# A change to a kernel

A Trainium2 kernel in raw Bass. Each change is traced through the code before it is run; then its result is given, and at the end why.

## The inputs

From the reference program:

~~~python
D_MODEL = 1024
BATCH = 1
SEQ = 1024
DEPTH = 2
D_MIX = D_MODEL
HEAD_DIM = 64
D_M = D_MIX // 4
M_HEADS = D_M // HEAD_DIM
M_CHUNK = 64
D_A = D_MIX // 4
A_HEADS = D_A // HEAD_DIM
IDX_HEADS = 4
IDX_DIM = 64
TOPK_MAX = 256
Q_BLOCK = 128
D_S = D_MIX // 2
S_HEADS = D_S // HEAD_DIM
S_GROUPS = 2
S_STATE = 128
S_CONV = 4
S_CHUNK = 64
CONV_DIM = D_S + 2 * S_GROUPS * S_STATE
ROPE_THETA = 500000.0
ROPE_DIM = HEAD_DIM // 4
D_FF = -(-8 * D_MODEL // (3 * 256)) * 256
EPS = 1e-6
N_IN = (4 * D_M + 2 * M_HEADS) + (3 * D_A + IDX_HEADS * IDX_DIM + IDX_DIM + IDX_HEADS) + (D_S + CONV_DIM + S_HEADS)
kernel_name = "hymba_style_mlstm_dsa_ssd_hybrid"
_drawn_inputs = setup_inputs
def setup_inputs(seed: int = 0) -> dict:
    key = jax.random.key(seed)
    ks = jax.random.split(key, 18)
    f32 = jnp.float32
    nrm = lambda k, shape, s: jax.random.normal(k, shape, f32) * s
    x = jax.random.normal(ks[0], (BATCH, SEQ, D_MODEL), f32)
    positions = jnp.broadcast_to(jnp.arange(SEQ, dtype=jnp.int32), (BATCH, SEQ))
    norm_w = 1.0 + nrm(ks[1], (DEPTH, 4, D_MODEL), 0.02)
    w_in = nrm(ks[2], (DEPTH, D_MODEL, N_IN), D_MODEL ** -0.5)
    i_bias = nrm(ks[3], (DEPTH, M_HEADS), 0.1)
    f_bias = jax.random.uniform(ks[4], (DEPTH, M_HEADS), f32, 3.0, 6.0)
    mlstm_gate_bias = jnp.concatenate([i_bias, f_bias], axis=-1)
    mlstm_norm_w = 1.0 + nrm(ks[5], (DEPTH, D_M), 0.02)
    conv_w = nrm(ks[6], (DEPTH, S_CONV, CONV_DIM), S_CONV ** -0.5)
    conv_b = nrm(ks[7], (DEPTH, CONV_DIM), 0.02)
    dt0 = jnp.exp(jax.random.uniform(ks[8], (DEPTH, S_HEADS), f32, math.log(1e-3), math.log(1e-1)))
    dt_bias = dt0 + jnp.log(-jnp.expm1(-dt0))
    a_log = jnp.log(jax.random.uniform(ks[9], (DEPTH, S_HEADS), f32, 1.0, 16.0))
    d_skip = 1.0 + nrm(ks[10], (DEPTH, S_HEADS), 0.1)
    ssd_norm_w = 1.0 + nrm(ks[11], (DEPTH, D_S), 0.02)
    w_out = nrm(ks[12], (DEPTH, D_MIX, D_MODEL), D_MIX ** -0.5)
    w_gate = nrm(ks[13], (DEPTH, D_MODEL, D_FF), D_MODEL ** -0.5)
    w_up = nrm(ks[14], (DEPTH, D_MODEL, D_FF), D_MODEL ** -0.5)
    w_down = nrm(ks[15], (DEPTH, D_FF, D_MODEL), D_FF ** -0.5)
    return {"x": x, "positions": positions, "norm_w": norm_w, "w_in": w_in,
            "mlstm_gate_bias": mlstm_gate_bias, "mlstm_norm_w": mlstm_norm_w,
            "conv_w": conv_w, "conv_b": conv_b, "dt_bias": dt_bias, "a_log": a_log,
            "d_skip": d_skip, "ssd_norm_w": ssd_norm_w, "w_out": w_out,
            "w_gate": w_gate, "w_up": w_up, "w_down": w_down}
def setup_inputs(seed=0):
    import zlib
    import numpy as np
    out = dict(_drawn_inputs(seed))
    spreads = {}
    factors = {}
    for name, (base, spread) in spreads.items():
        noise = np.random.default_rng([zlib.crc32(name.encode()), seed]).standard_normal(out[name].shape)
        drawn = base * np.exp(spread * noise) if base else spread * noise
        out[name] = __import__('jax').numpy.asarray(drawn.astype(out[name].dtype))
    for name, factor in factors.items():
        out[name] = (out[name] * factor).astype(out[name].dtype)
    return out
~~~

## The kernel

This version passes the check below. Parts that the changes do not touch are left out, as marked.

~~~python
from contextlib import ExitStack
import numpy as np
import concourse.bass as bass
from concourse import mybir
F32 = mybir.dt.float32
F32R = mybir.dt.float32r
F16 = mybir.dt.float16
BF16 = mybir.dt.bfloat16
U8 = mybir.dt.uint8
I32 = mybir.dt.int32
ACT = mybir.ActivationFunctionType
ALU = mybir.AluOpType
AX = mybir.AxisListType
P = 128
D = 1024
S = 1024
DEPTH = 2
KT = D // P
NT = S // P
# ... lines 20 to 61 left out
        self.sem, self.per_layer = sem, per_layer
# ... lines 63 to 87 left out
def build(nc, x, positions, norm_w, w_in, gate_b, m_norm_w, conv_w, conv_b, dt_bias, a_log, d_skip, s_norm_w,
# ... lines 89 to 91 left out
    xmid = nc.dram_tensor("xmid_scratch", [S, D], F32).ap()
    ctx = ExitStack()
    with ctx:
# ... lines 95 to 97 left out
        def sig(name, per_layer):
            if name not in signals:
                signals[name] = Signal(ctx.enter_context(nc.semaphore(name)), per_layer)
            return signals[name]
# ... lines 102 to 121 left out
        raw = [at(RAW + 4 * KB * s, f"raw{s}", [P, D]) for s in range(2)]
        whi = [at(SPLIT + 4 * KB * s, f"whi{s}", [P, D], F32R) for s in range(2)]
        wlo = [at(SPLIT + 8 * KB + 4 * KB * s, f"wlo{s}", [P, D], F32R) for s in range(2)]
        wo_over = [at(SPLIT + 4 * KB * i, f"wo_raw{k}", [P, D]) for i, k in enumerate((0, 4, 1, 5))]
        xres = [at(SPLIT + 8 * KB * s, f"xres{s}", [P, D]) for s in range(2)]
        mixn = [at(SPLIT + 4 * KB + 8 * KB * s, f"mixn{s}", [P, D]) for s in range(2)]
        cst = at(CONST, "cst", [P, N_CONST - P])
        NROW = CONST + 10784
        nrow = [at(NROW + 4 * KB * s, f"nrow{s}", [P, D]) for s in range(2)]
# ... lines 131 to 135 left out
        def after(name, shape, dt=F32):
# ... lines 137 to 150 left out
        tap = [after(f"tap{k}", [P, S]) for k in range(4)]
        score = after("score", [P, sum(width)])
# ... lines 153 to 157 left out
        ik = after("ik", [P, S])
# ... lines 159 to 186 left out
        wohi = {k: after(f"wohi{k}", [P, D], F32R) for k in (2, 3)}
        wolo = {k: after(f"wolo{k}", [P, D], F32R) for k in (2, 3)}
        assert top[0] == DOWN0
        wo_raw6 = after("wo_raw6", [P, D])
        ROOM = [CHUNKS + 10 * KB * i for i in range(4)]
        PADS = [r + 8 * KB for r in ROOM]
        BEHIND = CHUNKS + 40 * KB
        for k, r in zip((0, 1, 4, 5, 6, 7), ROOM + [BEHIND, BEHIND + 8 * KB]):
            wohi[k] = at(r, f"wohi{k}", [P, D], F32R)
            wolo[k] = at(r + 4 * KB, f"wolo{k}", [P, D], F32R)
        QUADS = BEHIND + 16 * KB
        normed_q = [[at(QUADS, "normed00", [P, 4, HALF]), at(QUADS + 8 * KB, "normed01", [P, 4, HALF])],
                    [at(MIX, "normed10", [P, 4, HALF]), at(CONST, "normed11", [P, 4, HALF])]]
        RINGS = QUADS + 16 * KB
        form_at = [(0, 8 * KB), (16 * KB, 24 * KB), (ROOM[0], ROOM[1]), (ROOM[2], ROOM[3]), (KEEP, KEEP + 8 * KB),
                   (32 * KB, 40 * KB), (48 * KB, 56 * KB)]
        form_hi = [at(a, f"form_hi{i}", [P, 4, HALF], F32R) for i, (a, b) in enumerate(form_at)]
        form_lo = [at(b, f"form_lo{i}", [P, 4, HALF], F32R) for i, (a, b) in enumerate(form_at)]
        form_sum = [at(b, f"form_sum{i}", [P, 4, HALF]) for i, (a, b) in enumerate(form_at)]
        ring_at = [(PADS[0], PADS[1]), (PADS[2], PADS[3]), (RINGS, RINGS + 2 * KB), (NROW, NROW + 2 * KB),
                   (NROW + 4 * KB, NROW + 6 * KB), (MIX + 8 * KB, RINGS + 4 * KB)]
        ring_hi = [at(a, f"ring_hi{i}", [P, HALF], F32R) for i, (a, b) in enumerate(ring_at)]
        ring_lo = [at(b, f"ring_lo{i}", [P, HALF], F32R) for i, (a, b) in enumerate(ring_at)]
        ring_sum = [at(b, f"ring_sum{i}", [P, HALF]) for i, (a, b) in enumerate(ring_at)]
        ff_raw = [at(DOWN0, "ff_raw0", [P, 2 * D]), at(RAW, "ff_raw1", [P, 2 * D])]
        gate_t = at(SPLIT, "gate_t", [P, 2, S])
        up_t = at(SPLIT + 8 * KB, "up_t", [P, 2, S])
        hhi = at(BEHIND, "hhi", [P, 2, S], F32R)
        hlo = at(BEHIND + 8 * KB, "hlo", [P, 2, S], F32R)
        yacc = [at(p, f"yacc{t}", [P, D]) for t, p in enumerate(
            (CONST, CONST + 4 * KB, QUADS + 12 * KB, QUADS + 8 * KB, QUADS + 4 * KB, QUADS, MIX, MIX + 4 * KB))]
        resid = [at(ROOM[t // 2] + 4 * KB * (t % 2), f"resid{t}", [P, D])[:, :] for t in range(NT)]
        square = at(KEEP, "square", [P, D])
        nrow_e = [at(KEEP + 8 * KB + 4 * KB * s, f"nrow_e{s}", [P, D]) for s in range(2)]
        def hi_tile(t, k0, k1):
            return act_hi[t // 4][:, k0:k1, (t % 4) * P:(t % 4 + 1) * P]
        def lo_tile(t, k0, k1):
            return act_lo[t // 4][:, k0:k1, (t % 4) * P:(t % 4 + 1) * P]
        def const(k, n):
            return cst[:, k - P:k - P + n]
        const_in = sig("const_in", 0)
        rot_step = sig("rot_step", 0)
        rot_act = sig("rot_act", 0)
        ident_in = sig("ident_in", 0)
        cs_in = sig("cs_in", 32)
        cleared = sig("cleared", 4)
        n1_in = sig("n1_in", 16)
        bcol_in = sig("bcol_in", 16 * 3)
        par_in = sig("par_in", 16 * 7)
        sm_in = sig("sm_in", 16 * 4)
        xa_in = [sig(f"xa_in{s}", 16 * 2) for s in range(4)]
        a_stat = sig("a_stat", 3 * NT)
        a_xn = sig("a_xn", NT)
        a_hi = sig("a_hi", NT)
        raw_in = [sig("raw_in0", 16 * 14), sig("raw_in1", 16 * 16)]
        w_hi = sig("w_hi", N_PROJ)
        w_lo = sig("w_lo", N_PROJ)
        half_pj = sig("half_pj", 2 * N_PROJ)
        half_ev = sig("half_ev", 2 * N_PROJ)
        spilled = [sig(f"spilled{s}", 16 * 10) for s in range(2)]
        aux_names = [("norm", t) for t in range(NT)] + ["iw", "cw", ("rope", 0), "cum", ("rope", 1), "gbrow", ("rope", 2), "arow"]
        for _m, _n, _after in ((0, 10, ("rope", 3)), (10, 10, ("rope", 4)), (20, 12, ("av", 0))):
            aux_names += [("idx", _m + _i) for _i in range(_n)] + [_after]
        aux_names += ["mcol", ("av", 1), ("rope", 5), ("rope", 6)]
        aux_at = {name: i for i, name in enumerate(aux_names)}
        n_aux = len(aux_names)
        aux_full = [sig(f"aux_full{s}", (n_aux + 1 - s) // 2) for s in range(2)]
        aux_free = [sig(f"aux_free{s}", (n_aux + 1 - s) // 2) for s in range(2)]
        rows_v = sig("rows_v", 12)
        rows_a = sig("rows_a", 5)
        act_fin = sig("act_fin", 2)
        rope_v = sig("rope_v", 3 * 3)
        rope_p = sig("rope_p", 3 * 4)
        acc = sig("acc", NT * AH)
        masked = sig("masked", NT)
        selected = sig("selected", NT - 2)
        taps = sig("taps", 4 * 8)
        y_add = sig("y_add", 2 + NT * FB)
        e_x = sig("e_x", NT)
        e_out = [sig(f"e_out{s}", 16 * NT // 2) for s in range(2)]
        conv = sig("conv", 3 * 8)
        csilu = sig("csilu", 8)
        f_in = [sig("f_in0", 16 * (FB + FB // 2 + 1)), sig("f_in1", 16 * (FB + FB // 2))]
        f_sum = sig("f_sum", 5 * 2 * FB)
        f_hi = sig("f_hi", N_FORMS)
        f_lo = sig("f_lo", N_FORMS)
        f_done = sig("f_done", N_FORMS)
        def pair(raw_t):
            return raw_t[:, :].rearrange("p (k n) -> p k n", n=2 * P)
        def weight_part(raw_t, k_half, unit):
            return pair(raw_t)[:, 4 * k_half:4 * k_half + 4, unit * P:(unit + 1) * P]
        WEIGHT_SUM = {1: ((0, 1), (1, 1), ALU.subtract), 2: ((0, 0), (1, 1), ALU.add), 3: ((1, 0), (0, 0), ALU.subtract),
                      4: ((1, 0), (1, 1), ALU.add), 6: ((0, 0), (0, 1), ALU.add)}
        WEIGHT_PART = {0: (1, 1), 5: (0, 0)}
        TOKEN_SUM = {0: ((0, 0), (0, 1), ALU.add), 2: ((0, 0), (1, 1), ALU.add), 4: ((0, 1), (1, 1), ALU.subtract),
                     5: ((1, 0), (1, 1), ALU.add), 6: ((1, 0), (0, 0), ALU.subtract)}
        TOKEN_PART = {1: (0, 0), 3: (1, 1)}
        SUMMED = {1: 1, 2: 2, 3: 3, 4: 4, 6: 5}
# ... lines 285 to 288 left out
        def aux(name):
            i = aux_at[name]
            s = i % 2
            return s, i // 2, ps[:, 2 + 2 * s:4 + 2 * s, :].rearrange("p a b -> p (a b)")
# ... lines 293 to 347 left out
        def norm_stat(act, L, t, src, junk, s):
            act.activation(junk, src, ACT.Square, accum_out=small[:, s:s + 1]).then_inc(a_stat.sem, 1)
            act.wait_ge(*a_stat(L, 3 * t + 1))
            act.activation(small[:, s + 1:s + 2], small[:, s:s + 1], ACT.Ln, bias=EPS, scale=1.0 / D).then_inc(a_stat.sem, 1)
            act.wait_ge(*a_stat(L, 3 * t + 2))
            act.activation(small[:, s + 2:s + 3], small[:, s + 1:s + 2], ACT.Exp, scale=-0.5).then_inc(a_stat.sem, 1)
        def norm_hi(act, L, t):
            s, n, bank = aux(("norm", t))
            act.wait_ge(*aux_full[s](L, n + 1))
            act.activation(hi_tile(t, 0, KT), tiles(bank), ACT.Copy).then_inc(a_hi.sem, 1)
        def normalise(v, L, t, dst, src, s):
            v.wait_ge(*a_stat(L, 3 * t + 3))
            v.scalar_tensor_tensor(out=dst, in0=src, scalar=small[:, s + 2:s + 3], in1=(nrow_e if L else nrow)[1][:, :],
                                   op0=ALU.mult, op1=ALU.mult).then_inc(a_xn.sem, 1)
        def norm_lo(v, L, t):
            s, n, bank = aux(("norm", t))
            v.wait_ge(*a_hi(L, t + 1))
            v.tensor_tensor(lo_tile(t, 0, KT), tiles(bank), hi_tile(t, 0, KT).bitcast(F32), ALU.subtract).then_inc(aux_free[s].sem, 1)
        def layer(L):
            def copied(name):
                s, n, _ = aux(name)
                return aux_free[s](L, n + 1)
            def projected(u, half=1):
                return half_pj(L, u + 2 * half + 1 if u < 2 else 2 * u + half + 1)
            def evicted(u, half=1):
                return half_ev(L, u + 2 * half + 1 if u < 2 else 2 * u + half + 1)
            rope_tiles = [(U_IK, ik[:, :]), (U_IQ, iq[:, 0]), (U_IQ + 1, iq[:, 1]), (U_AK, ak[:, 0]), (U_AK + 1, ak[:, 1]),
                          (U_AQ, aq[:, 0]), (U_AQ + 1, aq[:, 1])]
            rope_of = {u: i for i, (u, _) in enumerate(rope_tiles)}
            dec_row = small[0:MH, 16:24]
            work = ties[:, :].bitcast(F32)
            gpre = work[:, 0:192].rearrange("p (c q r) -> p c q r", q=3, r=8)
            gexp, gone, glog = [work[:, 192 + 128 * i:320 + 128 * i].rearrange("p (c q r) -> p c q r", q=2, r=8) for i in range(3)]
            csrc = work[:, 576:672].rearrange("p (c r) -> p c r", r=12)
            gsrc = work[:, 672:960].rearrange("p (c r) -> p c r", r=36)
            mpl = work[0:MH, 960:976]
            start_row = aq[0:MH, 1, :]
            idx_of = lambda e: range(4 * (e // 3) + 2 * (e % 3) - 2, 4 * (e // 3) + 2 * (e % 3)) if e % 3 else range(0)
            heads = lambda a, n: a.rearrange("p (h n) -> p h n", n=n)
            lg, pt, oatt = [iq[:, 0], iq[:, 1]], [ik[:, :], smw[:, :, :].rearrange("p k n -> p (k n)")], [cosf[:, 0:AH * HD], cosf[:, AH * HD:2 * AH * HD]]
            mx, nb, sm_, rs = 32, 36, 40, 48
            N_PAIRS = NT * AH
            pair23 = ps[:, 2:4, :].rearrange("p a b -> p (a b)")
            by_token = spill.rearrange("j p t -> p j t")
            early_in = sig("early_in", 32)
            chunk_in = [sig(f"chunk_in{s}", 16 * len(range(s, NT, PLACES))) for s in range(PLACES)]
            c_clear = sig("c_clear", 4)
            c_qk = sig("c_qk", N_PAIRS)
            c_max = sig("c_max", N_PAIRS)
            c_bias = sig("c_bias", N_PAIRS)
            c_exp = sig("c_exp", N_PAIRS)
            c_turn = sig("c_turn", N_PAIRS)
            c_pt = sig("c_pt", N_PAIRS)
            c_pv = sig("c_pv", N_PAIRS)
            c_out = sig("c_out", 2 * NT)
            c_cat = sig("c_cat", NT)
            c_hi = sig("c_hi", NT)
            c_lo = sig("c_lo", NT - KEPT)
            c_kept = sig("c_kept", KEPT)
            dots = lambda m: pair23 if m >= 4 * AH else ps[:, 2 + m % 2, :]
            kept = lambda c: tiles(score[:, sbase[c]:sbase[c] + 2 * P] if c else sinf[:, HALF:HALF + 2 * P])
            x_in = out if L else x
            def cos_sin(engine):
                if L:
                    engine.wait_ge(*cs_in(L, 32))
                else:
                    engine.wait_ge(rot_act.sem, 2)
# ... lines 415 to 436 stand in the diff
                    parameters(sp, L)
                else:
                    s, n, _ = aux(("norm", 1))
                    sp.wait_ge(*aux_full[s](L, n + 1))
                    sp.dma_start(cst[:, :], table[:, P:]).then_inc(const_in.sem, 16)
                    sp.wait_ge(*f_lo(L - 1, N_FORMS))
                sp.dma_start(cwr[0:4, :], row(L, conv_w)[0]).then_inc(par_in.sem, 16)
                sp.dma_start(cwr[4:5, :], row(L, conv_b)).then_inc(par_in.sem, 16)
                sp.dma_start(cwr[5:8, :], row(L, conv_w)[0, 0:3]).then_inc(par_in.sem, 16)
                if L:
                    sp.wait_ge(*a_xn(L, NT))
                    sp.dma_start(cosf[:, :], rot[0]).then_inc(cs_in.sem, 16)
                    sp.dma_start(sinf[:, :], rot[1]).then_inc(cs_in.sem, 16)
                for u in range(3, N_PROJ):
                    sp.wait_ge(*w_lo(L, u - 1))
                    load_unit(sp, L, u)
                    if L == 0 and u == U_AQ:
                        sp.wait_ge(rot_act.sem, 2)
                        sp.wait_ge(rot_step.sem, 9)
                        sp.dma_start(rot[0], cosf[:, :]).then_inc(cs_in.sem, 16)
                        sp.dma_start(rot[1], sinf[:, :]).then_inc(cs_in.sem, 16)
                        sp.wait_ge(*cs_in(L, 32))
                    if u == U_MO:
                        sp.wait_ge(*csilu(L, 8))
                        for s in range(2):
                            sp.wait_ge(*spilled[s](L, 16 * 4))
                        sp.dma_start(wc[0][:, 0:W_Z, :], by_token[:, 0:W_Z, 0:P]).then_inc(early_in.sem, 16)
                for s in range(2):
                    sp.wait_ge(*spilled[s](L, 16 * 9))
                sp.dma_start(wc[0][:, W_Z:W_MV, :], by_token[:, W_Z:W_MV, 0:P]).then_inc(early_in.sem, 16)
                for s in range(2):
                    sp.wait_ge(*spilled[s](L, 16 * 10))
                sp.dma_start(wc[0][:, W_MV:NW, :], by_token[:, W_MV:NW, 0:P]).then_inc(chunk_in[0].sem, 16)
            def a_gpsimd(pool):
                if L == 0:
                    clear_columns(pool)
                    clear_small(pool)
                else:
                    for t in (2, 3):
                        s, n, _ = aux(("norm", t))
                        pool.wait_ge(*aux_full[s](L, n + 1))
                pool.memset(stage[0][:, 0:3], 0.0).then_inc(cleared.sem, 1)
                pool.memset(stage[1][:, 0:3], 0.0).then_inc(cleared.sem, 1)
                def lo(u):
                    pool.wait_ge(*w_hi(L, u + 1))
                    pool.tensor_tensor(wlo[u % 2][:, :], raw[u % 2][:, :], whi[u % 2][:, :].bitcast(F32), ALU.subtract)\
                        .then_inc(w_lo.sem, 1)
                def rotate(i):
# ... lines 485 to 491 left out
                    pool.tensor_tensor(tap[3][:, :], tap[3][:, :], sinf[:, :], ALU.mult).then_inc(rope_p.sem, 1)
                    pool.wait_ge(*rope_p(L, n + 2))
                    pool.tensor_tensor(dst, dst, tap[3][:, :], ALU.add).then_inc(rope_p.sem, 1)
                def conv_sum(j):
                    pool.wait_ge(*taps(L, 4 * j + 2))
                    pool.tensor_tensor(tap[0][:, :], tap[0][:, :], tap[1][:, :], ALU.add).then_inc(conv.sem, 1)
                    pool.wait_ge(*taps(L, 4 * j + 4))
                    pool.tensor_tensor(tap[2][:, :], tap[2][:, :], tap[3][:, :], ALU.add).then_inc(conv.sem, 1)
                    pool.wait_ge(*conv(L, 3 * j + 2))
                    pool.tensor_tensor(tap[0][:, :], tap[0][:, :], tap[2][:, :], ALU.add).then_inc(conv.sem, 1)
# ... lines 502 to 515 left out
            def a_scalar(act):
# ... lines 517 to 520 left out
                def evac(u, half):
# ... lines 522 to 527 left out
                    if half == 0:
# ... lines 529 to 531 left out
                        elif v in (U_AV, U_AV + 1):
                            s, n, _ = aux(("av", v - U_AV))
                            act.wait_ge(*aux_full[s](L, n + 1))
                        elif v >= U_XBC:
                            act.wait_ge(*spilled[v % 2](L, 16 * ((v - U_XBC) // 2 + 1)))
                    f = ACT.Copy
                    k = 1.0
                    if U_SZ <= u < U_SZ + 4:
                        f = ACT.Silu
                    if U_MO <= u < U_MO + 2:
                        f = ACT.Sigmoid
                    if U_MK <= u < U_MK + 2:
                        k = HD ** -0.5
                    act.wait_ge(*projected(u, half))
                    act.activation(stage[u % 2][:, 3 + half * HALF:3 + (half + 1) * HALF], ps[:, half, :], f, scale=k)\
                       .then_inc(half_ev.sem, 1)
                def rope_copy(i):
                    s, n, bank = aux(("rope", i))
                    act.wait_ge(*aux_full[s](L, n + 1))
                    if i >= 1:
                        act.wait_ge(*(rope_v(L, 3 * i) if i <= 3 else rope_p(L, 3 * (i - 3))))
                    act.activation(tap[3][:, :], bank, ACT.Copy).then_inc(aux_free[s].sem, 1)
                def columns(name, dst, src):
                    s, n, bank = aux(name)
                    act.wait_ge(*aux_full[s](L, n + 1))
                    act.activation(dst, src(bank), ACT.Copy).then_inc(aux_free[s].sem, 1)
                def spill_unit(u):
                    j = u - U_XBC
                    act.dma_start(spill[j], stage[u % 2][:, 3:]).then_inc(spilled[u % 2].sem, 16)
                def conv_silu(u):
                    act.wait_ge(*conv(L, 3 * (u - U_XBC) + 3))
                    act.activation(stage[u % 2][:, 3:], tap[0][:, :], ACT.Silu).then_inc(csilu.sem, 1)
                    act.wait_ge(*csilu(L, u - U_XBC + 1))
                    spill_unit(u)
                def conv_taps(u):
                    act.wait_ge(*evicted(u))
                    if u == U_XBC:
                        act.wait_ge(*copied("cw"))
                        act.wait_ge(*cleared(L, 4))
                        act.wait_ge(*rope_p(L, 12))
                        act.wait_ge(*acc(L, NT * AH))
                    for k in range(4):
                        act.activation(tap[k][:, :], stage[u % 2][:, k:k + S], ACT.Identity,
                                       bias=convc[:, u - U_XBC, 4:5] if k == 3 else 0.0,
                                       scale=convc[:, u - U_XBC, k:k + 1]).then_inc(taps.sem, 1)
                if L == 0:
                    act.preload_act_table_set("natural_log_exp_and_others")
                    for t in range(NT + 2):
                        if t < NT:
# ... lines 581 to 587 stand in the diff
                            first_hi(act, L, t // 2 - 2)
                def whole(u):
                    evac(u, 0)
                    evac(u, 1)
                    if u + 2 < N_PROJ:
                        hi(u + 2)
                def relu(m):
                    s, n, bank = aux(("idx", m))
                    w = width[m // AH]
                    act.wait_ge(*aux_full[s](L, n + 1))
                    if m >= 2:
                        act.wait_ge(*acc(L, m - 1))
                    act.activation(tap[m % 2][:, 0:w], bank[:, 0:w], ACT.Relu).then_inc(aux_free[s].sem, 1)
                def extras(v):
                    if v in rope_of and v > U_IQ + 1:
                        rope_copy(rope_of[v])
                    if v in (U_AV, U_AV + 1):
                        columns(("av", v - U_AV), avr[:, :, P * (v - U_AV):P * (v - U_AV + 1)], tiles)
                def exps(m):
                    c, h = divmod(m, AH)
                    act.wait_ge(*c_bias(L, m + 1))
                    if h == 0 and c >= 2:
                        act.wait_ge(*c_out(L, 2 * (c - 2) + 1))
                    act.activation(lg[m % 2][:, 0:width[c]], lg[m % 2][:, 0:width[c]], ACT.Exp,
                                   bias=small[:, nb + m % 2:nb + m % 2 + 1], scale=HD ** -0.5,
                                   accum_out=small[:, sm_ + AH * (c % 2) + h:sm_ + AH * (c % 2) + h + 1]).then_inc(c_exp.sem, 1)
                def turned_out(m):
                    act.wait_ge(*c_turn(L, m + 1))
                    if m >= 2:
                        act.wait_ge(*c_pv(L, m - 1))
                    act.activation(pt[m % 2][:, 0:width[m // AH]],
                                   ps[:, 4:6, :].rearrange("p a b -> p (a b)")[:, 0:width[m // AH]],
                                   ACT.Copy).then_inc(c_pt.sem, 1)
                def hi_rows(c):
                    act.wait_ge(*c_cat(L, c + 1))
                    dst = kept(c) if c < KEPT else hi_tile(c, 2, 4)
                    act.activation(dst, tiles(ps[:, 6 + c % 2, 256:512]), ACT.Copy).then_inc(c_hi.sem, 1)
                def kept_hi(c):
                    act.wait_ge(*projected(N_PROJ - 1))
                    act.wait_ge(*c_hi(L, c + 1))
                    act.activation(hi_tile(c, 2, 4), kept(c), ACT.Copy).then_inc(c_kept.sem, 1)
                def gate_columns():
                    s, n, bank = aux("iw")
                    act.wait_ge(*aux_full[s](L, n + 1))
                    act.activation(iwc[:, :, :], tiles(bank)[:, :, R_IW:R_IW + AH], ACT.Copy)
# ... lines 633 to 639 left out
                def gate_rows():
                    s, n, bank = aux("arow")
                    act.wait_ge(*aux_full[s](L, n + 1))
# ... lines 643 to 647 left out
                def gate_decays():
                    s, n, bank = aux("mcol")
# ... lines 650 to 737 left out
            def a_tensor(pe):
# ... lines 739 to 757 left out
                def take(name):
                    s, n, bank = aux(name)
# ... lines 760 to 762 left out
                def swap_halves(i):
                    u, _ = rope_tiles[i]
                    s, bank = take(("rope", i))
                    pe.wait_ge(*evicted(u))
                    for half in range(2):
                        mm = pe.matmul(ps[:, 2 + 2 * s + half, :], const(K_ROT, P),
                                       stage[u % 2][:, 3 + half * HALF:3 + (half + 1) * HALF], start=True, stop=True)
                    mm.then_inc(aux_full[s].sem, 1)
                def turn(name, src):
                    s, bank = take(name)
                    for j in range(NT):
                        mm = pe.transpose(tiles(bank)[:, j], src[:, j * P:(j + 1) * P], ident[:, :])
                    mm.then_inc(aux_full[s].sem, 1)
                def cumulate():
                    s, bank = take("cum")
                    pe.wait_ge(*rows_v(L, 6))
                    pe.matmul(bank[:, 0:96], const(K_TRI, P), csrc.rearrange("p c r -> p (c r)"), start=True, stop=True)\
                      .then_inc(aux_full[s].sem, 1)
                def gate_rows(name, src, w):
                    s, bank = take(name)
                    pe.wait_ge(*rows_v(L, 8))
                    for c in range(NT):
                        mm = pe.matmul(bank[0:w, c * P:(c + 1) * P], src[:, c], ident[:, :], start=True, stop=True)
                    mm.then_inc(aux_full[s].sem, 1)
                def gate_columns():
                    s, bank = take("mcol")
                    pe.wait_ge(*rows_a(L, 4))
                    pe.wait_ge(*copied("arow"))
                    for c in range(NT):
                        pe.matmul(bank[:, MH * c:MH * (c + 1)], mrow[0:MH, c * P:(c + 1) * P], ident[0:MH, 0:MH], start=True, stop=True)
                    for h in range(MH):
                        pe.matmul(bank[:, 32 + 16 * h:48 + 16 * h], const(K_SEL + P * h, P)[0:MH], mpl,
                                  start=True, stop=True)
                    for h in range(SH):
                        pe.matmul(bank[:, 96 + 8 * h:104 + 8 * h], const(K_SEL + P * h, P)[0:SH],
                                  arow[0:SH, P - 1::P], start=True, stop=True)
                    for p in range(2):
                        mm = pe.matmul(bank[:, 160 + 8 * p:168 + 8 * p], const(K_PAIR + P * p, P)[0:MH], dec_row,
                                       start=True, stop=True)
                    mm.then_inc(aux_full[s].sem, 1)
                def conv_columns():
                    s, bank = take("cw")
                    pe.wait_ge(*par_in(L, 16 * 7))
                    for j in range(KT):
                        mm = pe.matmul(bank[:, 8 * j:8 * j + 8], cwr[0:8, j * P:(j + 1) * P], ident[0:8, 0:8], start=True, stop=True)
                    mm.then_inc(aux_full[s].sem, 1)
                if L == 0:
# ... lines 810 to 816 stand in the diff
                    quarter(0, 0)
                    quarter(0, 1)
                    normed(6)
                    normed(7)
                    quarter(1, 0)
                    quarter(1, 1)
                else:
                    pe.wait_ge(*y_add(L - 1, 2 + NT * FB - 1))
                    pe.wait_ge(*copied(("norm", 2)))
                    pe.wait_ge(*copied(("norm", 3)))
                    quarter(0, 0)
                    normed(5)
                    quarter(0, 1)
                    normed(6)
                    quarter(1, 0)
                    normed(7)
                    quarter(1, 1)
                pe.wait_ge(*copied(("norm", NT - 1)))
                pe.wait_ge(*copied(("norm", NT - 2)))
                for u in range(2):
                    quarter(u, 2)
                    quarter(u, 3)
                pe.wait_ge(const_in.sem, 32 + 16 * L)
                pe.wait_ge(*evicted(0))
                turn("iw", smr[:, :])
                conv_columns()
                project(2)
                swap_halves(0)
                cumulate()
                project(3)
                swap_halves(1)
                gate_rows("gbrow", gsrc, 36)
                def index_pair(m):
                    c, h = divmod(m, AH)
                    two = [take(("idx", m + i)) for i in range(2)]
                    for b0 in range(0, width[c], HALF):
                        b1 = min(b0 + HALF, width[c])
                        for i, (s, bank) in enumerate(two):
                            mm = pe.matmul(bank[:, b0:b1], iq[HD * i:HD * (i + 1), h // 2, c * P:(c + 1) * P],
                                           ik[HD * i:HD * (i + 1), b0:b1], start=True, stop=True)
                            if b1 == width[c]:
                                mm.then_inc(aux_full[s].sem, 1)
                def extras(v):
                    if v in rope_of and v > U_IQ + 1:
                        swap_halves(rope_of[v])
                    if v in (U_AV, U_AV + 1):
                        pe.wait_ge(*evicted(v))
                        turn(("av", v - U_AV), stage[v % 2][:, 3:])
# ... lines 865 to 920 left out
                        eighth(u, e)
                        for m in idx_of(8 * (u - 5) + e)[::2]:
                            index_pair(m)
                    extras(u - 1)
                gate_columns()
                for u in range(8, U_EARLY):
                    project(u)
                    extras(u - 1)
                for u in range(U_EARLY, U_EARLY + EARLY // 2):
                    attend(2 * (u - U_EARLY))
                    quarter(u, 0)
                    attend(2 * (u - U_EARLY) + 1)
                    quarter(u, 1)
                    quarter(u, 2)
                    quarter(u, 3)
                for u in range(U_EARLY + EARLY // 2, U_LATE):
                    project(u)
                for u in range(U_LATE, N_PROJ):
                    for e in range(8):
                        eighth(u, e)
                        attend(EARLY + 8 * (u - U_LATE) + e)
                for k in range(N_PAIRS, N_PAIRS + 4):
                    attend(k)
                cat_turn(NT - 1)
            def a_vector(v):
                def angles():
                    v.wait_ge(const_in.sem, 32)
                    v.tensor_copy(ang, smr[:, :].bitcast(I32)).then_inc(rot_step.sem, 1)
                    v.wait_ge(rot_step.sem, 1)
                    v.tensor_scalar(ang, ang, const(K_FRQ, 1), None, ALU.mult).then_inc(rot_step.sem, 1)
                    v.wait_ge(rot_step.sem, 2)
                    v.tensor_scalar(turns, ang, float(1 / (2 * np.pi)), 12582912.0, ALU.mult, ALU.add).then_inc(rot_step.sem, 1)
                    v.wait_ge(rot_step.sem, 3)
                    v.tensor_scalar(turns, turns, 12582912.0, None, ALU.subtract).then_inc(rot_step.sem, 1)
                    for i, part in enumerate(TWO_PI_PARTS):
                        v.wait_ge(rot_step.sem, 4 + i)
                        v.scalar_tensor_tensor(out=ang, in0=turns, scalar=-part, in1=ang,
                                               op0=ALU.mult, op1=ALU.add).then_inc(rot_step.sem, 1)
                    v.wait_ge(rot_step.sem, 7)
                    v.tensor_scalar(ang, ang, 3.1415925, -3.1415925, ALU.min, ALU.max).then_inc(rot_step.sem, 1)
                    v.tensor_copy(below[:, :], const(K_NEG, P))
                    v.tensor_copy(unit_b[:, :], ident[:, :])
                    v.tensor_scalar(minus_b[:, :], ident[:, :], -1.0, None, ALU.mult)
                if L == 0:
# ... lines 965 to 971 stand in the diff
                    v.wait_ge(rot_act.sem, 3)
                    v.tensor_scalar(cosf[:, :], half_sin, -2.0, 1.0, ALU.mult, ALU.add).then_inc(rot_step.sem, 1)
                cos_sin(v)
                v.wait_ge(*par_in(L, 16 * 7))
                step = [0]
                def then(ins):
                    ins.then_inc(rows_v.sem, 1)
                    step[0] += 1
                    v.wait_ge(*rows_v(L, step[0]))
                def rope_first(i):
                    u, dst = rope_tiles[i]
                    v.wait_ge(*evicted(u))
                    v.tensor_tensor(dst, stage[u % 2][:, 3:], cosf[:, :], ALU.mult).then_inc(rope_v.sem, 1)
                def rope_rest(i):
                    u, dst = rope_tiles[i]
                    v.wait_ge(*copied(("rope", i)))
                    v.tensor_tensor(tap[3][:, :], tap[3][:, :], sinf[:, :], ALU.mult).then_inc(rope_v.sem, 1)
                    v.wait_ge(*rope_v(L, 3 * i + 2))
                    v.tensor_tensor(dst, dst, tap[3][:, :], ALU.add).then_inc(rope_v.sem, 1)
                def gate_logs():
                    pre = gpre[:, :, 1:3, :]
                    v.memset(start_row, 0.0)
                    v.memset(mpl[:, 0:1], 0.0)
                    v.memset(gsrc, 0.0)
                    v.wait_ge(*copied("iw"))
                    then(v.scalar_tensor_tensor(out=gexp, in0=pre, scalar=-1.0, in1=pre, op0=ALU.mult, op1=ALU.min))
                    v.wait_ge(*rows_a(L, 2))
                    then(v.tensor_scalar(gone, gexp, 1.0, None, ALU.add))
                    v.wait_ge(*rows_a(L, 3))
                    then(v.scalar_tensor_tensor(out=gone, in0=gone, scalar=1.0, in1=gexp, op0=ALU.subtract, op1=ALU.subtract))
                    then(v.tensor_tensor(glog, glog, gone, ALU.subtract))
                    v.scalar_tensor_tensor(out=csrc[:, :, 0:MH], in0=gpre[:, :, 1, 0:MH], scalar=0.0, in1=glog[:, :, 0, 0:MH],
                                           op0=ALU.min, op1=ALU.subtract)
                    then(v.scalar_tensor_tensor(out=scol[:, :, 3, :], in0=gpre[:, :, 2, :], scalar=0.0, in1=glog[:, :, 1, :],
                                                op0=ALU.max, op1=ALU.add))
                    then(v.scalar_tensor_tensor(out=csrc[:, :, MH:MH + SH], in0=scol[:, :, 3, :], scalar=-1.0,
                                                in1=rate.rearrange("p (o h) -> p o h", o=1).broadcast_to([P, NT, SH]),
                                                op0=ALU.mult, op1=ALU.mult))
                def gate_sums():
                    s, n, bank = aux("cum")
                    cum = bank[:, 0:96].rearrange("p (c r) -> p c r", r=12)
                    v.wait_ge(*aux_full[s](L, n + 1))
                    v.tensor_copy(gsrc[:, :, 32:32 + MH], cum[:, :, 0:MH])
                    then(v.tensor_tensor(gcol[:, :, 0, :], gpre[:, :, 0, 0:MH], cum[:, :, 0:MH], ALU.subtract))
                    v.tensor_copy(scol[:, :, 0, :], cum[:, :, MH:MH + SH]).then_inc(aux_free[s].sem, 1)
                    then(v.tensor_copy(gsrc[:, :, 0:MH], gcol[:, :, 0, :]))
                def gate_maxima():
                    s, n, bank = aux("gbrow")
                    v.wait_ge(*aux_full[s](L, n + 1))
# ... lines 1021 to 1026 left out
                def gate_decays():
                    s, n, bank = aux("mcol")
                    v.wait_ge(*aux_full[s](L, n + 1))
# ... lines 1030 to 1052 left out
                for m in range(NT * AH):
                    c, h = divmod(m, AH)
                    sc = score[:, sbase[c]:sbase[c] + width[c]]
                    v.wait_ge(*copied(("idx", m)))
                    src = tap[m % 2][:, 0:width[c]]
# ... lines 1058 to 1065 left out
                for c in range(NT):
                    diag = score[:, sbase[c] + c * P:sbase[c] + width[c]]
# ... lines 1068 to 1070 left out
                for c in range(2):
                    n = score[:, sbase[c]:sbase[c] + width[c]]
# ... lines 1073 to 1076 left out
                def maximum(m):
# ... lines 1078 to 1084 left out
                    v.tensor_tensor_reduce(lg[m % 2][:, 0:width[c]], dots(m)[:, 0:width[c]],
                                           score[:, sbase[c]:sbase[c] + width[c]], 1.0, -3.4e38, ALU.add, ALU.max,
# ... lines 1087 to 1112 left out
                of = lambda c: score[:, sbase[c]:sbase[c] + width[c]]
# ... lines 1114 to 1282 left out
            def stats(act, done, at_count, src, junk, s):
                act.activation(junk, src, ACT.Square, accum_out=small[:, s:s + 1]).then_inc(done.sem, 1)
                act.wait_ge(*done(L, at_count + 1))
                act.activation(small[:, s + 1:s + 2], small[:, s:s + 1], ACT.Ln, bias=EPS, scale=1.0 / D).then_inc(done.sem, 1)
# ... lines 1287 to 1295 left out
            def b_sync(sp):
# ... lines 1297 to 1304 left out
                def x_tile(t):
                    if t >= 2:
                        sp.wait_ge(*x_out[t % 2](L, 16 * (t // 2)))
                        sp.wait_ge(*d_xn(L, t - 1))
                    sp.dma_start(xres[t % 2][:, :], x_in[t * P:(t + 1) * P, :]).then_inc(xr_in[t % 2].sem, 16)
# ... lines 1310 to 1324 left out
                sp.dma_start(nrow[0][:, :], row(L, norm_w)[:, 1].broadcast_to([P, D])).then_inc(d_par.sem, 16)
                sp.dma_start(nrow[1][:, :], row(L, norm_w)[:, 2].broadcast_to([P, D])).then_inc(d_par.sem, 16)
                sp.wait_ge(*wo_lo_p(L, 3))
                x_tile(0)
                sp.wait_ge(*wo_lo_p(L, 4))
                x_tile(1)
# ... lines 1331 to 1334 left out
                for t in range(NT):
                    sp.wait_ge(*d_x(L, t + 1))
                    sp.dma_start(xmid[t * P:(t + 1) * P, :], xres[t % 2][:, :]).then_inc(x_out[t % 2].sem, 16)
                    if t + 2 < NT:
                        x_tile(t + 2)
# ... lines 1340 to 1839 left out
            down_part = lambda raw_t, q: raw_t[:, :].rearrange("p (j n) -> p j n", n=D)[:, q // 2, (q % 2) * HALF:(q % 2 + 1) * HALF]
            def e_sync(sp):
# ... lines 1842 to 1848 left out
                def load_down(k, f_needed, s):
                    load(ff_raw[s][:, :].rearrange("p (j n) -> p j n", n=D), f_needed,
# ... lines 1851 to 1862 left out
                for t in range(NT):
                    if t == 0:
                        sp.wait_ge(*f_done(L, end + 3))
                    if t == 4:
                        sp.wait_ge(*f_done(L, end + 5))
                        sp.dma_start(nrow_e[0][:, :], row(L, norm_w)[:, 3].broadcast_to([P, D])).then_inc(e_par.sem, 16)
                        if N < DEPTH:
                            sp.dma_start(nrow_e[1][:, :], row(N, norm_w)[:, 0].broadcast_to([P, D])).then_inc(n1_in.sem, 16)
# ... lines 1871 to 1881 left out
            def e_gpsimd(pool):
# ... lines 1883 to 1921 left out
                for t in range(NT):
                    ins = pool.memset(yacc[t][:, :], 0.0)
# ... lines 1924 to 1943 left out
                for t in range(NT):
                    pool.wait_ge(*e_yn(L, t + 1))
                    pool.wait_ge(*e_in[t % 2](L, 16 * (NT // 2)))
                    pool.tensor_tensor(resid[t], resid[t], yacc[t][:, :], ALU.add).then_inc(e_x.sem, 1)
                    if N < DEPTH and t in (5, 6):
                        first_lo(pool, N, t - 5)
            def e_scalar(act):
# ... lines 1951 to 2037 left out
                def stat_y(t):
# ... lines 2039 to 2041 left out
                    stats(act, e_stat, 3 * t, yacc[t][:, :], square[:, :], STAT_Y + 3 * (t % 4))
                def stat_x(t):
# ... lines 2044 to 2046 left out
                    norm_stat(act, N, t, resid[t], square[:, :], STAT_X + 3 * (t % 4))
# ... lines 2048 to 2058 left out
            def e_tensor(pe):
# ... lines 2060 to 2079 left out
                def down(k, f, slots, place, turning=False):
                    def turn_next(t):
                        s, n, bank = aux(("norm", t))
# ... lines 2083 to 2087 left out
                        for j in range(NT):
                            mm = pe.transpose(tiles(bank)[:, j], yacc[t][:, j * P:(j + 1) * P], ident[:, :])
                        mm.then_inc(aux_full[s].sem, 1)
# ... lines 2091 to 2134 left out
            def e_vector(v):
# ... lines 2136 to 2172 left out
                def add_tile(k, t, place):
# ... lines 2174 to 2176 left out
                    v.tensor_tensor(yacc[t][:, :], yacc[t][:, :], place(t), ALU.add).then_inc(y_add.sem, 1)
# ... lines 2178 to 2235 left out
                for step in range(NT + 3):
# ... lines 2237 to 2239 left out
                    if 0 <= t < NT:
                        s = STAT_Y + 3 * (t % 4)
                        v.wait_ge(*e_stat(L, 3 * t + 3))
                        v.scalar_tensor_tensor(out=yacc[t][:, :], in0=yacc[t][:, :], scalar=small[:, s + 2:s + 3],
                                               in1=nrow_e[0][:, :], op0=ALU.mult, op1=ALU.mult).then_inc(e_yn.sem, 1)
                    t = step - 2
                    if N < DEPTH and 0 <= t < NT:
                        normalise(v, N, t, yacc[t][:, :], resid[t], STAT_X + 3 * (t % 4))
# ... lines 2248 to 2274 left out
        for L in range(DEPTH):
# ... lines 2276 to 2279 left out
def kernel(**inputs):
# ... lines 2281 to 2285 left out
    host["x"] = host["x"].reshape(S, D)
# ... lines 2287 to 2290 left out
    out = nc.dram_tensor("out", (S, D), F32, kind="ExternalOutput").ap()
    build(nc, *args, out)
    r = _run(nc, [arrays], core_ids=[0])
    return r.results[0]["out"].reshape(1, S, D)
~~~

## The check

Each version is built for the chip and then run in the instruction-level simulator with its race detector on. The run must end, and the outputs must be finite and agree with the reference within bounds. A version can fail by a data race, a semaphore race, a deadlock, NaN or inf, wrong values, a read of memory that it has not written, or a refusal by the build. The simulator fills memory that was never written with NaN and refuses most reads of bytes that still belong to an earlier tile. The race detector takes semaphore waits and drains, with what follows from them, as order. Queue order serves between TensorE's matmuls and transposes, except in the row-tile case below; on another engine it does not order a compute instruction's write after an earlier compute instruction's read, whatever the distance. It also counts as data races, when nothing orders them, two engines on one PSUM bank and 32-partition quadrant, reads included; two matmuls from different row tiles of one tiling mode into one bank and quadrant; and two Pool instructions in which different Q7 cores both read or both write the same 16 partitions, the cores being counted from each operand's start partition. A wait on an engine's compute instruction covers its earlier compute instructions. Most reads of SBUF or PSUM bytes last written under another tensor's name are refused, padding included.

## Change 1, to the kernel above

~~~diff
--- before.py
+++ after.py
@@ -415,22 +415,20 @@
                     engine.wait_ge(rot_step.sem, 9)
             ang, turns, half_sin = aq[:, 0], aq[:, 1], ak[:, 0]
             N_STAT = 48
+            def x_place(t):
+                return tap[t][:, :] if t < 4 else score[:, (t - 4) * D:(t - 3) * D]
             def a_sync(sp):
                 def x_tile(t):
-                    if t >= 4:
-                        sp.wait_ge(*aux_full[aux(("norm", t - 4))[0]](L, aux(("norm", t - 4))[1] + 1))
-                    sp.dma_start(tap[t % 4][:, :], x_in[t * P:(t + 1) * P, :]).then_inc(xa_in[t % 4].sem, 16)
+                    sp.dma_start(x_place(t), x_in[t * P:(t + 1) * P, :]).then_inc(xa_in[t % 4].sem, 16)
                 if L == 0:
                     sp.dma_start(ident[:, :], table[:, 0:P]).then_inc(ident_in.sem, 16)
                     x_tile(0)
                     x_tile(1)
                     sp.dma_start(nrow[1][:, :], row(L, norm_w)[:, 0].broadcast_to([P, D])).then_inc(n1_in.sem, 16)
-                    x_tile(2)
-                    x_tile(3)
+                    for t in range(2, NT):
+                        x_tile(t)
                     small_weights(sp, L)
                     load_unit(sp, L, 1)
-                    for t in range(4, NT):
-                        x_tile(t)
                     sp.dma_start(cst[:, :], table[:, P:]).then_inc(const_in.sem, 16)
                     sp.dma_start(smr[:, :].bitcast(I32), positions.broadcast_to([P, S])).then_inc(const_in.sem, 16)
                     load_unit(sp, L, 2)
@@ -581,7 +579,7 @@
                             act.wait_ge(*xa_in[t % 4](L, 16 * (t // 4 + 1)))
                             if t >= 4:
                                 act.wait_ge(*a_xn(L, t - 3))
-                            norm_stat(act, L, t, tap[t % 4][:, :], ik[:, :], N_STAT + 3 * (t % 4))
+                            norm_stat(act, L, t, x_place(t), ik[:, :], N_STAT + 3 * (t % 4))
                         if t >= 2:
                             norm_hi(act, L, t - 2)
                         if t in (4, 6):
@@ -810,7 +808,7 @@
                     pe.wait_ge(ident_in.sem, 16)
                 def normed(t):
                     pe.wait_ge(*a_xn(L, t + 1))
-                    turn(("norm", t), yacc[t][:, :] if L else tap[t % 4][:, :])
+                    turn(("norm", t), yacc[t][:, :] if L else x_place(t))
                 if L == 0:
                     for t in range(6):
                         normed(t)
@@ -965,7 +963,7 @@
                     v.wait_ge(*n1_in(L, 16))
                     for t in range(NT + 2):
                         if t < NT:
-                            normalise(v, L, t, tap[t % 4][:, :], tap[t % 4][:, :], N_STAT + 3 * (t % 4))
+                            normalise(v, L, t, x_place(t), x_place(t), N_STAT + 3 * (t % 4))
                         if t >= 2:
                             norm_lo(v, L, t - 2)
                     angles()
~~~

### Trace

1. Hunks in the diff's order.
 - a_sync: adds `x_place(t)`, which is `tap[t]` for t<4 and `score[:, (t-4)*D:(t-3)*D]` above. It drops the `aux_full` wait for t>=4, and all eight x loads now come before `small_weights`. It touches `tap0..3`, `score` and `xa_in0..3`.
 - a_scalar: the source of `norm_stat` becomes `x_place(t)`. The waits around it are unchanged.
 - a_tensor: `turn(("norm", t), ...)` reads `x_place(t)` for L == 0.
 - a_vector: `normalise` reads and writes `x_place(t)`.

2. Are the `score` slices in bounds? The allocation is `score = after("score", [P, sum(width)])`, and the definition of `width` is left out. The uses fit width[c] = (c+1)*128: `diag` runs from c*P to width[c], `ik` has S columns, and `cum`-style tiles number NT = 8. The sum is 128*36 = 4608 columns. Tile 7 takes columns 3072 to 4095, so it fits with 512 to spare. Each slice is [P, 1024] F32, the same shape as a `tap`. No new allocation is made, so there is no space question.

3. Who writes the `score` bytes, and under what name, before the first read? DMA t=4 writes `score` columns 0..1023 under the name `score`. The Square activation, the `scalar_tensor_tensor` and the transposes then read them under that same name. Later score writes in a_vector come after `v.wait_ge(*copied(("idx", m)))`. That wait depends on TensorE `index_pair`, which TensorE issues after all the `turn(("norm", t))` transposes, with `pe.wait_ge(*copied(("norm", NT - 1)))` between them. So the index scores cannot overwrite a normalised tile that is still being read. The same chain covers `tap`: its first later writer is `rope_copy`, behind `aux_full` of a rope bank.

4. Which waits went with the removed block? The old code was:
 `if t >= 4: sp.wait_ge(*aux_full[aux(("norm", t - 4))[0]](L, ...))`.
 It did two jobs. One was write-after-read protection on `tap[t % 4]`. Tiles 4..7 have their own bytes now, so that job has gone. The other was indirect: `aux_full` for norm t-4 follows the TensorE wait `a_xn(L, t - 3)`, then the VectorE wait `a_stat(L, 3*(t-4)+3)`, then ScalarE's `act.wait_ge(*xa_in[t % 4](L, 16 ...))`. So load t was issued only after load t-4 had landed and its count had been consumed. Does anything replace that second job?

5. The new Sync queue at L == 0 runs: ident, x0, x1, nrow, x2, x3, x4, x5, x6, x7, `small_weights`. No `wait_ge` is printed among these x loads. Semaphore by semaphore:
 - xa_in0: x0 adds 16 and x4 adds 16, both in flight.
 - xa_in1: x1 and x5.
 - xa_in2: x2 and x6.
 - xa_in3: x3 and x7.

6. The consumer line is `act.wait_ge(*xa_in[t % 4](L, 16 * (t // 4 + 1)))`.
 - First trip, t=0: it waits for xa_in0 >= 16. The semaphore can climb to 32 from x0 and x4 together, so 16 can come from x0 alone, x4 alone, or a mixture such as 10 from x0 and 6 from x4.
 - t=3: xa_in3 >= 16 can likewise be met by x3 or x7.
 - t=4: xa_in0 >= 32 needs both loads in full and is exact. t=7 is the same on xa_in3.
 The four waits at t=0..3 are therefore ambiguous.

7. Does issue order on the Sync queue close this? The Trainium skill's DMA page says that one DMA's 16 increments come from engines that finish independently, and that completion is not FIFO per issuing engine. For two DMAs in flight on one semaphore it gives exactly this case: the lower wait can pass before the earlier DMA has fully landed, because the later one's early completions fill the count. It asks for one semaphore per slot in flight. Issue order does not close the question.

8. Could another wait order x4's increments after the t=0 wait? ScalarE has `if t >= 4: act.wait_ge(*a_xn(L, t - 3))`, but that holds ScalarE and not the Sync queue. `small_weights` and `load_unit(sp, L, 1)` follow the x loads. `x_tile` itself now contains only the `dma_start`. No printed line orders load t+4 after the wait for tile t.

9. Does the rest of the kernel rely on shared counts in this way? In e_gpsimd the residual loads share two semaphores, and the consumer waits for the whole total: `pool.wait_ge(*e_in[t % 2](L, 16 * (NT // 2)))`. That wait is exact at any completion order. The x loads in phase b gate reuse through `d_xn` and `x_out`. The changed loads have neither form.

10. What follows from a wrong early pass? ScalarE would read `tap[0]` in Square while x0 may still be writing partitions of it, and VectorE would then normalise in place through `a_stat`. That is also a data race between the DMA write and the ScalarE read. It comes from the same ambiguous count.

11. Remaining places. The `small` statistic slots N_STAT + 3*(t % 4) are reused by t and t+4, and ScalarE still waits for `a_xn(L, t - 3)`, so tile t-4 has been normalised first. The in-place `normalise` waits for `a_stat` 3t+3, after Square has read. TensorE's `turn` waits for `a_xn(L, t + 1)`. At L = 1 `normed` reads `yacc` and the x loads are absent. Totals per semaphore are still 2*16 = 32, matching `16 * 2`, so no wait starves and no deadlock arises.

12. Weighing. Placement, shapes and later reuse hold. The fault is the intermediate waits xa_in[0..3] >= 16 with two unordered 16-count DMAs in flight on each semaphore. It is present on every schedule by structure, at the first ScalarE wait of the kernel. The data race on `tap[0]` is its consequence and ranks behind it. Wrong values would need a bad completion order. The forecast is a semaphore race.

Verdict before the run: it fails with a semaphore race (chance of passing: 7 in 100).

### Result

The version failed with a semaphore race.

~~~text
SemaphoreRace: Activation (I-308) waits for semaphore $110 xa_in0 >= 16, which can be met by SP (I-53) (incremented it to 16) and also by SP (I-58) (incremented it to 32): on hardware the wait may pass after either.
~~~

## Trying a fix

Steps 5 to 7 found it: Activation I-308 is the t=0 wait for xa_in0 >= 16; SP I-53 and I-58 match x0 and x4, five issues apart. A repair can order load t+4 after load t's full count. Waiting in `x_tile` does this without new semaphores; the other three pairs go through it too.

~~~diff
--- before.py
+++ after.py
@@ -420,4 +420,6 @@
             def a_sync(sp):
                 def x_tile(t):
+                    if t >= 4:
+                        sp.wait_ge(*xa_in[t % 4](L, 16))
                     sp.dma_start(x_place(t), x_in[t * P:(t + 1) * P, :]).then_inc(xa_in[t % 4].sem, 16)
                 if L == 0:
~~~

Each of x4 to x7 is issued only after its semaphore's first 16 have arrived, so its increments follow those that ScalarE counts, and the later waits for 32 stay exact. Sync waits only on its own earlier loads, so no cycle arises; totals and space are unchanged. All eight loads still precede `small_weights`, in their own places. The remaining risk is a left-out line that relied on the removed `aux_full` waits or touches `score` early. Chance of passing: 88 in 100.

The patched version passed the check.

The pass confirms that the wait in `x_tile` gives the first 16 of each `xa_in` one source; the patched version was not run on a chip. The patch cures the fault but adds more order than needed: x4 to x7 no longer overlap the load sharing their semaphore, and later Sync loads queue behind. A semaphore per tile would avoid this. The forecast's doubt about left-out lines did not show; no other printed place needs mending.

## Why change 1 failed

The message and the Trainium skill's DMA page give the rule: a wait can pass before the earlier DMA has landed, because a later one on the same semaphore fills the count. An increment that a wait does not count is safe when it is ordered after that wait, or after the increments which the wait counted. Before the change the `aux_full` wait of norm t-4 gave that order. The page reports stale partitions on trn2, so a chip could be harmed too (not run for this kernel).

The trace in hindsight. The forecast was right, and for the cause that the message reports. Steps 4 to 7 decided it. Step 2 rested on the left-out definition of `width`; the pass of the patched version, which keeps `x_place`, settles that the `score` slices are in bounds for the check, and agrees with what steps 3 and 11 say about later reuse. The possible race on `tap[0]` in step 10 was not reported; it follows from the ambiguous count, and the patched version passes without it.

To carry over. When a change gives DMA loads separate buffers and drops the reuse wait, check whether that wait also kept two loads on one semaphore apart; an intermediate count over two DMAs in flight does not show which has landed.
